# A change to a kernel

A Trainium2 kernel in Tile. Each change is traced through the code before it is run; then its result is given, and at the end why.

## The inputs

From the reference program:

~~~python
D_MODEL = 1024
BATCH = 1
SEQ = 1024
DEPTH = 1
RET_HEADS = 4
RET_DK = 256
RET_DV = 512
RET_CHUNK = 128
RET_QK_W = RET_HEADS * RET_DK
RET_V_W = RET_HEADS * RET_DV
ATT_GROUPS = ((128, 1), (512, 4), (2048, 16))
N_ATT_GROUPS = len(ATT_GROUPS)
ATT_HEADS_PER_GROUP = 4
ATT_HEAD_DIM = 128
ATT_GROUP_W = ATT_HEADS_PER_GROUP * ATT_HEAD_DIM
N_ATT_HEADS = N_ATT_GROUPS * ATT_HEADS_PER_GROUP
REL_BUCKETS = 32
REL_MAX_DIST = 2048
D_FF = 4 * D_MODEL
N_BRANCHES = 2
RMS_EPS = 1e-6
GN_EPS = 1e-5
ROPE_BASE = 10000.0
IN_SIZES = ([RET_QK_W, RET_QK_W, RET_V_W, RET_V_W]
            + [ATT_GROUP_W] * (3 * N_ATT_GROUPS)
            + [D_MODEL] * N_BRANCHES)
IN_COLS = sum(IN_SIZES)
IN_OFFSETS = [sum(IN_SIZES[:i + 1]) for i in range(len(IN_SIZES) - 1)]
kernel_name = "hybrid_retention_dilated_attn_block"
_drawn_inputs = setup_inputs
def setup_inputs(seed: int = 0) -> dict:
    key = jax.random.key(seed)
    ks = jax.random.split(key, 18)
    nrm = jax.random.normal
    f32 = jnp.float32
    return {
        "x": nrm(ks[0], (BATCH, SEQ, D_MODEL), f32),
        "c": nrm(ks[1], (BATCH, D_MODEL), f32),
        "w_ada": nrm(ks[2], (DEPTH, D_MODEL, 6 * D_MODEL), f32) * D_MODEL ** -0.5,
        "b_ada": nrm(ks[3], (DEPTH, 6 * D_MODEL), f32) * 0.02,
        "norm1_g": 1.0 + 0.02 * nrm(ks[4], (DEPTH, D_MODEL), f32),
        "w_in": nrm(ks[5], (DEPTH, D_MODEL, IN_COLS), f32) * D_MODEL ** -0.5,
        "rel_bias": nrm(ks[6], (REL_BUCKETS, N_ATT_HEADS), f32) * 0.5,
        "ret_gn_g": 1.0 + 0.02 * nrm(ks[7], (DEPTH, RET_V_W), f32),
        "ret_gn_b": 0.02 * nrm(ks[8], (DEPTH, RET_V_W), f32),
        "w_ret_out": nrm(ks[9], (DEPTH, RET_V_W, D_MODEL), f32) * RET_V_W ** -0.5,
        "w_att_out": nrm(ks[10], (DEPTH, ATT_GROUP_W, D_MODEL), f32) * ATT_GROUP_W ** -0.5,
        "w_o": nrm(ks[11], (DEPTH, D_MODEL, D_MODEL), f32) * D_MODEL ** -0.5,
        "norm2_g": 1.0 + 0.02 * nrm(ks[12], (DEPTH, D_MODEL), f32),
        "w_ff1": nrm(ks[13], (DEPTH, D_MODEL, D_FF), f32) * D_MODEL ** -0.5,
        "w_ff2": nrm(ks[14], (DEPTH, D_FF, D_MODEL), f32) * D_FF ** -0.5,
        "norm_f_g": 1.0 + 0.02 * nrm(ks[15], (D_MODEL,), f32),
    }
def setup_inputs(seed=0):
    import zlib
    import numpy as np
    out = dict(_drawn_inputs(seed))
    spreads = {}
    factors = {'norm1_g': 5.291,
     'ret_gn_g': 21.418,
     'ret_gn_b': 21.525,
     'norm2_g': 13.749,
     'norm_f_g': 21.063,
     'rel_bias': 14.762}
    for name, (base, spread) in spreads.items():
        noise = np.random.default_rng([zlib.crc32(name.encode()), seed]).standard_normal(out[name].shape)
        drawn = base * np.exp(spread * noise) if base else spread * noise
        out[name] = __import__('jax').numpy.asarray(drawn.astype(out[name].dtype))
    for name, factor in factors.items():
        out[name] = (out[name] * factor).astype(out[name].dtype)
    return out
~~~

## The kernel

This version passes the check below. Parts that the changes do not touch are left out, as marked.

~~~python
import itertools
import math
from contextlib import ExitStack
import numpy as np
import concourse.bass as bass
import concourse.tile as tile
from concourse import mybir
from concourse._compat import with_exitstack
F32 = mybir.dt.float32
F32R = mybir.dt.float32r
AF = mybir.ActivationFunctionType
ALU = mybir.AluOpType
AX = mybir.AxisListType
P = 128
# ... lines 15 to 44 left out
class Steps:
# ... lines 46 to 49 left out
    def mark(self):
        self.marks.append(sum(len(loads) for loads, _, _ in self.steps))
    def add(self, body, loads=(), manual=False):
        self.steps.append((list(loads), body, manual))
    def run(self, pre):
# ... lines 55 to 70 left out
        def prepare(s, room, only=False):
# ... lines 72 to 74 left out
            while len(results[s]) < len(loads):
# ... lines 76 to 80 left out
                elif only:
# ... lines 82 to 84 left out
                results[s].append(prep(raws.pop(state["used"])))
# ... lines 86 to 100 left out
                        done = sum(getattr(p, "weight", False) for _, p in self.steps[t][0][:len(results[t])])
                        prepare(t, room - done, t == s + 2)
                        room -= weights_of(t)
                        if len(results[t]) < len(self.steps[t][0]):
                            break
                body(*args)
@with_exitstack
def block_kernel(ctx, tc, io, stop=None, dbg=None):
    nc = tc.nc
    ctx.enter_context(tc.manual_schedule())
    def fv(t):
        return t.bitcast(F32)
    dram = ctx.enter_context(tc.tile_pool(name="dram", bufs=1, space=bass.MemoryType.DRAM))
    cst = ctx.enter_context(tc.tile_pool(name="cst", bufs=1))
    wraw = ctx.enter_context(tc.tile_pool(name="wraw", bufs=3))
    whl = ctx.enter_context(tc.tile_pool(name="whl", bufs=3))
    PS = {}
    def banks(single):
        if PS:
            PS["ctx"].close()
        PS["i"] = PS.get("i", 0) + 1
        PS["ctx"] = ExitStack()
        PS["p"] = PS["ctx"].enter_context(tc.tile_pool(name=f"psum{PS['i']}", bufs=2, space=bass.MemoryType.PSUM,
                                                       reuse_waits="tile"))
        PS["n"] = 8 if single else 4
    banks(True)
    def ps_mm(name):
        return PS["p"].tile([P, 2, 512], F32, tag="mm", bufs=2, name=name)
    def ps_s(name, shape=(P, 512)):
        return PS["p"].tile(list(shape), F32, tag="s", bufs=PS["n"], name=name)
    vec = cst.tile([P, VC_W], F32, name="vec")
    ct = cst.tile([P, CS_W], F32, name="ct")
    mods = cst.tile([P, 48], F32, name="mods")
    a1 = cst.tile([P, NK], F32, name="a1")
    a2 = cst.tile([P, NK], F32, name="a2")
    dsh = cst.tile([P, NK // 2], F32, name="dsh")
    pad = cst.tile([P, 2 * NK], F32, name="ng2")
    ng2 = pad[:, :NK]
    gnt = cst.tile([P, 64], F32, name="gnt")
    gnv = gnt[:, :32], gnt[:, 32:]
    ident = ct[:, CS_ID:CS_ID + P]
    ones = ct[:, CS_ONE:CS_ONE + 1]
    mhalf = ct[:, CS_MH:CS_MH + 8]
    SH1, SC1, G1, SH2, SC2, G2 = (8 * i for i in range(6))
    steps = Steps(nc, wraw, 3)
    def split_w(raw):
        hi = whl.tile([P, 1024], F32R, tag="wh", name=raw.name + "h")
        lo = whl.tile([P, 1024], F32R, tag="wl", name=raw.name + "l")
        nc.scalar.copy(hi, raw)
        nc.vector.tensor_sub(lo, raw, fv(hi))
        return hi, lo
    split_w.weight = True
    def mm3(outs, w, xs, first, last, skip=False):
        wh, wl = w
        for o, (xh, xl) in zip(outs, xs):
            nc.tensor.matmul(o, wl, xh, start=first, stop=False, skip_group_check=skip)
        for o, (xh, xl) in zip(outs, xs):
            nc.tensor.matmul(o, wh, xl, start=False, stop=False, skip_group_check=skip)
        for o, (xh, xl) in zip(outs, xs):
            nc.tensor.matmul(o, wh, xh, start=False, stop=last, skip_group_check=skip)
    def wk(w, k):
        return w[0][:, k * P:(k + 1) * P], w[1][:, k * P:(k + 1) * P]
    ORDER = ("11", "s1", "s3", "s2", "12", "22", "s4")
    OPERAND = {"11": "11", "12": "21", "s1": "t1", "s2": "t2", "s3": "t3", "22": "t4", "s4": "22"}
    BANK = {"11": 0, "12": 0, "s1": 1, "s4": 1, "s2": 2, "s3": 3, "22": 3}
    class Blocks:
        def __init__(self, name, operands, slots, kept, place, sums, temps, out):
# ... lines 168 to 174 stand in the diff
                b21, b22 = self.raw[q, 2][:, :512], self.raw[q, 2][:, 512:]
                if self.low and self.low[:2] == (q, {"s2": "s1", "s4": "s2"}.get(n)):
                    self.flush()
                if n[0] == "s":
                    if n == "s1":
                        self.s[q] = self.sums(f"{self.name}s{q}")
                    src = self.s[q][:, int(n == "s3")]
                    x, y = {"s1": (b21, b22), "s2": (src, b11), "s3": (b21, b11), "s4": (src, b12)}[n]
                    nc.vector.tensor_add(src, x, y)
                else:
                    src = {"11": b11, "12": b12, "22": b22}[n]
                kind = self.slots.pop(0)
                t = self.place(kind, f"{self.name}w{q}{n}")
                nc.scalar.copy(t[:, :512], src)
                self.flush()
                self.low = q, n, t, src
                self.w[q, n] = t, kind
        def flush(self):
            if self.low:
                _, _, t, src = self.low
                self.low = None
                nc.vector.tensor_sub(t[:, 512:], src, fv(t[:, :512]))
        def mm(self, q, n, ms=range(4)):
            if self.low and self.low[:2] == (q, n):
                self.flush()
            bank = BANK[n]
            ps = self.ps.setdefault(q, [None] * 4)
            if ps[bank] is None:
                ps[bank] = ps_s(f"{self.name}p{q}{bank}")
            t, kind = self.w[q, n]
            for m in ms:
                mm3([ps[bank]], (t[:, m * P:m * P + P], t[:, 512 + m * P:512 + m * P + P]), [self.x[OPERAND[n], m]],
                    m == 0 and n not in ("12", "s4", "22"), m == 3, True)
            if ms[-1] == 3 and self.kept(kind):
                self.slots.append(kind)
        def post(self, q, n):
            a, d, b, c = self.ps[q]
            if n == "11":
                self.t[q] = self.temps(f"{self.name}t{q}")
# ... lines 214 to 220 stand in the diff
            elif n == "12":
                self.out(q, "11", a)
            elif n == "22":
                self.out(q, "21", c, u)
            elif n == "s4":
                self.out(q, "12", u, d)
        def run(self, items, sums, before=lambda q, n: None, after=lambda q, n: None, ahead=()):
            items_ahead = lambda i: i + 1 < len(items) and items[i + 1][1] in ahead
            for i, (q, n) in enumerate(items):
                before(q, n)
                self.mm(q, n)
                if n in ahead:
                    self.post(q, n)
                while sums and len(self.slots) > 1:
# ... lines 235 to 241 stand in the diff
    right0 = r0.enter_context(tc.tile_pool(name="right0", bufs=1, side="right"))
    cb = right0.tile([P, 1024], F32, name="cb")
    hpool_ctx = ExitStack()
    hpool = hpool_ctx.enter_context(tc.tile_pool(name="hpool", bufs=1))
    hh = [hpool.tile([P, S], F32R, name=f"hh{k}") for k in range(NK)]
    hl = [hpool.tile([P, S], F32R, name=f"hl{k}") for k in range(NK)]
    def halves(h, l):
        return [(h[:, :512], l[:, :512]), (h[:, 512:], l[:, 512:])]
    hx = [halves(hh[k], hl[k]) for k in range(NK)]
    decay = right0.tile([P, H * C], F32, name="decay")
    cs = right0.tile([P, 2, S], F32, name="cossin")
    x_ctx = ExitStack()
    xpool = x_ctx.enter_context(tc.tile_pool(name="xpool", bufs=1, reuse_waits="tile"))
    def x4(name, dt=F32):
        return xpool.tile([P, 1024], dt, tag="x", bufs=26, name=name)
    xt = [x4(f"xt{k}") for k in range(NK)]
    rb1 = x4("rb1")
    onehot = [x4("onehot0"), x4("onehot1")]
    rows = [x4("rows"), onehot[1][:, 384:]]
    brow_d = [dram.tile([12, 384], F32, name=f"browd{g}") for g in range(3)]
    bias_d = [[dram.tile([P, 384], F32, name=f"biasd{g}_{a}") for a in range(4)] for g in range(3)]
    early = {}
    def early_load(k):
        for i in (SC1 + k, SH1 + k):
            early[i] = x4(f"em{i}")
            nc.sync.dma_start(early[i], io["w_ada"][i])
        nc.sync.dma_start(xt[k], io["xT"][k])
    def rstd_rows(acc, name, pool, meanwhile=None):
        nb = acc.shape[1] // P
        ss = ps_s(name + "ss")
        for b in range(nb):
            nc.tensor.matmul(ss[:, b:b + 1], acc[:, b * P:(b + 1) * P], ones, start=True, stop=True)
        if meanwhile:
            meanwhile()
        return rstd_of(ss[:, :nb], name, pool)
    def rstd_of(ss, name, pool):
        nb = ss.shape[1]
        rs = pool.tile([P, 8], F32, tag="rs", bufs=2, name=name + "rs")
        nc.vector.tensor_scalar(rs[:, :nb], ss, 1.0 / D, RMS_EPS, op0=ALU.mult, op1=ALU.add)
        nc.gpsimd.tensor_tensor(rs[:, :nb], rs[:, :nb], mhalf[:, :nb], op=ALU.pow)
        return rs
    def rstd_bcast(rs, b0, nb, name):
        rb = ps_s(name + "rb")
        for b in range(nb):
            nc.tensor.matmul(rb[:, b * P:(b + 1) * P], rs[:, b0 + b:b0 + b + 1].to_broadcast([P, P]),
                             ident, start=True, stop=True)
        return rb[:, :nb * P]
    bs1 = xpool.tile([P, NK], F32, name="bs1")
    rel = xpool.tile([P, 12], F32, name="rel")
    dsh1 = xpool.tile([P, NK // 2], F32, name="dsh1")
    ss1 = xpool.tile([P, NK], F32, name="ss1")
    first = {"lows": []}
    def bias_cut(t, g):
        return t[0][:, 384 * g:384 * g + 384] if g < 2 else t[1][:, :384]
    def startup(issue, prepare, limits):
        limits = iter(limits)
        first["release"] = lambda: issue(next(limits))
        crow, orow = x4("crow")[:1], x4("orow")[:1, :P]
        nc.vector.memset(rel[32:33], 1.0)
        nc.vector.memset(orow, 1.0)
        nc.sync.dma_start(crow, io["c"])
        xn = [x4(f"xn{b}") for b in range(NC)]
        for b in range(NC):
            nc.sync.dma_start(xn[b], io["x"][b])
            if b == 1:
                nc.sync.dma_start(rel[:32], io["rel_bias"])
# ... lines 308 to 334 left out
        first["lows"].pop(0)()
        mod1(1, (SH1,))
    def bias_rows(g):
# ... lines 338 to 340 left out
        nc.scalar.copy(r, ps)
# ... lines 342 to 411 left out
        shape, dt, bufs = R_SMALL[n]
# ... lines 413 to 416 left out
    yt_d = {n: dram.tile([P, 8, 512], F32, name=f"y{n}") for n in ("t1", "t2", "t3", "t4")}
    YB = ("11", "12", "21", "22")
    WN = ("11", "12", "22", "s1", "s2", "s3", "s4")
    wv_d = {n: [dram.tile([P, 1024], F32, name=f"wrv{n}{j}") for j in range(4)] for n in WN}
    ws_d = {n: [dram.tile([P, 1024], F32, name=f"wro{n}{j}") for j in range(4)] for n in WN}
    WB = {"s1": 2, "s3": 2, "11": 0, "12": 1, "22": 3}
    copies = [(d, src, n, j) for d, src in ((wv_d, "w_rv"), (ws_d, "w_ret_out"))
              for ns in (("s1", "s3"), ("11",), ("12",), ("22",)) for j in range(4) for n in ns]
    def copy_block():
        if copies:
            d, src, n, j = copies.pop(0)
            nc.sync.dma_start(d[n][j], io[src][WB[n], j])
            if n == "s3":
                quarter_sums(d, io[src], j)
    def quarter_sums(d, src, j):
        s1, s2, s3, s4 = (d[f"s{i}"][j] for i in (1, 2, 3, 4))
        def add(out, x):
            nc.gpsimd.dma_start(out, x, accum_op=ALU.add, max_dma_last_dim=8192)
        add(s1, src[3, j])
        add(s3, src[0, j])
        nc.gpsimd.dma_start(s2, s1)
        add(s2, src[0, j])
        nc.gpsimd.dma_start(s4, s2)
        add(s4, src[1, j])
# ... lines 441 to 448 left out
    def result_sums():
# ... lines 450 to 452 left out
        dma_sum(yt_d["t2"], yt_d["t1"], b22)
        dma_sum(yt_d["t4"], yt_d["t2"], b21)
# ... lines 455 to 458 left out
    def fetch(i):
# ... lines 460 to 462 left out
        elif i == 0:
# ... lines 464 to 477 left out
    def jit_qk(i):
# ... lines 479 to 484 left out
        nc.scalar.copy(t[:, 0], src)
        nc.gpsimd.tensor_sub(t[:, 1], src, fv(t[:, 0]))
        hd["j", i] = t
    def s_kt(i):
# ... lines 489 to 503 left out
        nc.scalar.copy(sm, ps[:, :C])
        nc.vector.tensor_add(sm, sm, ps[:, C:2 * C])
        nc.vector.tensor_mul(sm, sm, decay[:, h * C:(h + 1) * C])
        nc.scalar.copy(smh, sm)
# ... lines 508 to 515 left out
    def on_T(h, c):
# ... lines 517 to 522 left out
        for e in range(4):
            nc.scalar.copy(hd["on", h][e][:, c * C:(c + 1) * C], po[:, e, :])
# ... lines 525 to 535 left out
    def chunk(h, c, ahead, w=None):
# ... lines 537 to 551 left out
        if c < NC - 1:
            kh, kl = hd["k", g]
            for i in range(2):
                kv = ps_s(f"kv{h}{c}{i}")
                mm3([kv], (kh[:, i, :], kl[:, i, :]), [(vh, vl)], True, True)
                kvs.append(kv)
# ... lines 558 to 565 left out
        ahead(2)
# ... lines 567 to 574 left out
        if c < NC - 1:
            for i in range(2):
                nc.scalar.copy(sh[:, i, :], st[:, i, :])
# ... lines 578 to 606 left out
    def av_k(g, k, w):
# ... lines 608 to 621 left out
        for c in range(NC) if k == NK - 1 else ():
# ... lines 623 to 625 left out
            nc.scalar.copy(o, av[g][c])
            nc.sync.dma_start(va_d[g][c * C:(c + 1) * C], o)
    def split_first(raw):
        hi = whl.tile([P, 1024], F32R, tag="wh", name=raw.name + "h")
        lo = whl.tile([P, 1024], F32R, tag="wl", name=raw.name + "l")
        nc.scalar.copy(hi, raw)
        first["lows"].append(lambda: nc.vector.tensor_sub(lo, raw, fv(hi)))
        return hi, lo
    split_first.weight = True
    def av_first(kk):
        def body(ahead, w):
            for k in (2 * kk, 2 * kk + 1):
                if k == 0:
                    for j, rb in enumerate(first["rb"]):
                        nc.scalar.copy(rb1[:, 512 * j:512 * j + 512], rb)
                if k % 2 == 0:
                    ahead(1)
                if k + 1 < NK:
                    h1_mods(k + 1)
                    h1_scale(k + 1)
                    if first["lows"]:
                        first["lows"].pop(0)()
# ... lines 648 to 650 left out
                    elif k + 2 < NK:
# ... lines 652 to 681 left out
    for m in range(4):
# ... lines 683 to 685 left out
        XA["t4", m] = hh[2 * m][:, 512:], hl[2 * m][:, 512:]
    def sums_of_h(name):
        low = None
        for m in range(4):
# ... lines 690 to 696 left out
            elif name == "t3":
                r = e1
                nc.vector.scalar_tensor_tensor(r, e1, dsh1[:, m:m + 1], o1, op0=ALU.add, op1=ALU.subtract)
            elif name == "t2":
# ... lines 701 to 705 left out
            if name != "t4":
                t = x4(f"xa{name}{m}", F32R)
                XA[name, m] = t[:, :512], t[:, 512:]
            if low:
                nc.vector.tensor_sub(low[0], low[1], fv(low[2]))
            hi, lo = XA[name, m]
            nc.scalar.copy(hi, r)
            low = lo, r, hi
        nc.vector.tensor_sub(low[0], low[1], fv(low[2]))
    AB = {}
    ABW = io["w_av"]
    def avb_tile(n, part, name):
        if n in (2, 4, 6) or n > 11:
            return x4(name, F32R)
        return whl.tile([P, 1024], F32R, tag="w" + part, name=name)
# ... lines 721 to 730 left out
    def avb_sum(j, n):
# ... lines 732 to 734 left out
        avb_add(pairs_of(AB["s", j]), {"s1": "22", "s2": "11", "s4": "12"}[n], j)
    ABSEQ = ("11", "12", "s1", "s2", "s3", "22", "s4")
    def avb_fetch(i, j):
        n = ABSEQ[i]
        raw = AB["w", i, j] = cs[:, j] if n == "s3" else x4(f"abr{n}{j}")
        nc.sync.dma_start(pairs_of(raw), avb_src("21" if n == "s3" else "22", j))
        if n == "s3":
            avb_add(pairs_of(raw), "11", j)
    def avb_split(m, j=None):
        n = m if j is None else 2 * m + j
        sign = 1.0 if j is None else float(VPLAN[ABSEQ[m]][1])
        if j is not None and ABSEQ[m] in ("s1", "s2", "s4"):
# ... lines 747 to 756 left out
        if j is not None and ABSEQ[m] in ("s1", "s2"):
            avb_sum(j, {"s1": "s2", "s2": "s4"}[ABSEQ[m]])
# ... lines 759 to 774 left out
    def avb_post(i, p):
# ... lines 776 to 780 left out
        if n in ("11", "s2"):
            nc.scalar.copy(r1, ps)
# ... lines 783 to 788 left out
        elif n == "s3":
            nc.vector.tensor_sub(r2, r2, ps)
        elif n == "22":
# ... lines 792 to 794 left out
        blk = {"12": "11", "s4": "12", "s3": "22", "22": "21"}[n]
        c = p + 4 * (int(blk[1]) - 1)
        nc.sync.dma_start(va_d[int(blk[0])][c * C:(c + 1) * C], r1 if n == "s4" else r2)
    def av_blocks(ahead):
# ... lines 799 to 801 left out
        work = {(0, 0): [lambda: avb_split(2), lambda: avb_split(3)],
                (0, 1): [lambda: sums_of_h("t1")], (0, 2): [lambda: avb_split(2, 0)],
                (0, 3): [lambda: sums_of_h("t3")], (1, 0): [lambda: avb_split(2, 1)],
                (2, 0): [lambda: sums_of_h("t2")],
# ... lines 806 to 809 left out
                (3, 2): [lambda: sums_of_h("t4"), tables],
# ... lines 811 to 816 left out
                (5, 2): [lambda: a_load(1, 1), lambda: a_load(1, 2), lambda: BA.prep((0, "s3"))],
                (5, 3): [lambda: BA.prep((0, "s2"))]}
# ... lines 819 to 829 left out
    NA = len(PAIRS)
    OA = {}
    def a_load(q, part):
# ... lines 833 to 835 left out
        if q == 0 or q % 2 == 0 and part == 2:
            r = x4(f"wa{q}{part}")
        else:
            r = wraw.tile([P, 1024], F32, tag="raw", name=f"wa{q}{part}")
        nc.sync.dma_start(r, src[2 * i + part - 1])
        BA.raw[q, part] = r
# ... lines 842 to 849 left out
    def a_out(q, n, x, y=None):
# ... lines 851 to 858 left out
        elif pair[0] == "a" and pair[1] == 2:
# ... lines 860 to 868 left out
        if n in ("12", "21"):
            if pair[0] == "g":
                dst = gate_d[GATES[2 * pair[1] + i]]
            elif pair[0] == "a":
# ... lines 873 to 891 left out
    def queries_keys(ahead):
# ... lines 893 to 895 left out
        sums = [(q, n) for q in range(NA) for n in ORDER][4:]
        while len(BA.slots) > 1:
            BA.prep(sums.pop(0))
        def before(q, n):
            if n == ORDER[0] and q + 2 < NA:
                for part in (1, 2):
                    a_load(q + 2, part)
        turns = []
        def after(q, n):
            if n in ("s1", "s2", "12"):
# ... lines 906 to 910 left out
            if n == ORDER[-1] and PAIRS[q][0] == "r":
                while turns:
                    drain(turns.pop())
                turns.append(rotate(q))
            if q == NA - 1 and n in ("12", "s4"):
                v_load(n == "s4")
# ... lines 917 to 919 left out
        BA.run([(q, n) for q in range(NA) for n in ORDER], sums, before, after)
        while turns:
            drain(turns.pop())
        values(ahead)
    VPLAN = {"11": ("11", 1, "a"), "12": ("21", 1, "b"), "s1": ("t1", 1, "c"), "s2": ("t2", -1, "a"),
             "s3": ("t3", -1, "a"), "22": ("t4", -1, "a"), "s4": ("22", 1, "c")}
    VSEQ = [(hp, n) for hp in range(2) for n in VPLAN]
    V = {"post": []}
    def v_place(i, part, j):
        name = f"vw{part}{i}{j}"
        return whl.tile([P, 1024], F32R, tag="w" + part, name=name) if i % 3 == 1 and i < 13 else x4(name, F32R)
# ... lines 931 to 935 left out
    def v_w(i, j):
# ... lines 937 to 939 left out
        V["low", i, j] = lo, hi, sign
    def v_low(i, j):
        lo, hi, sign = V.pop(("low", i, j))
# ... lines 943 to 956 left out
    def v_post(i, p):
# ... lines 958 to 962 left out
        if n in ("11", "s2"):
            nc.scalar.copy(r1, ps)
# ... lines 965 to 969 left out
        if n != "s4" and i > len(VSEQ) - 4:
            t = x4(f"vo{i}{p}", F32R).rearrange("p (a b) -> p a b", a=2)
        elif n != "s4":
# ... lines 973 to 976 left out
        else:
            src, dst = {"12": (r1, r1), "s3": (r2, r2), "s4": (r1, r2)}[n]
            (nc.vector.tensor_sub if n == "s3" else nc.vector.tensor_add)(dst, src, ps)
            nc.scalar.copy(t[:, 0], dst)
            nc.vector.tensor_sub(t[:, 1], dst, fv(t[:, 0]))
        blk = {"12": "11", "s4": "12", "s3": "22", "22": "21"}[n]
        nc.sync.dma_start(v_d[2 * hp + int(blk[0]) - 1][:, p + 4 * (int(blk[1]) - 1)], fv(t))
    def values(ahead):
# ... lines 985 to 987 left out
        for i, (hp, n) in enumerate(VSEQ):
            if i + 2 <= last:
                v_load(i + 2)
            for p in range(4):
                v_mm(i, p)
                if V["post"]:
                    v_post(*V["post"].pop())
                V["post"].append((i, p))
# ... lines 996 to 1007 left out
                if i == last - 1 and p == 3:
                    ahead(2)
# ... lines 1010 to 1013 left out
        v_post(*V["post"].pop())
# ... lines 1015 to 1021 left out
    steps.add(av_blocks, manual=True)
    steps.add(queries_keys, manual=True)
    later_mods = [G1 + k for k in range(NK)] + [SH2 + k for k in range(NK)] + \
                 [SC2 + k for k in range(NK)] + [G2 + k for k in range(NK)]
    for h in range(H):
        for c in range(NC):
            steps.add((lambda h, c: lambda ahead, *w: chunk(h, c, ahead, *w))(h, c),
# ... lines 1029 to 1099 left out
    def k_split(pair, g, a, ps):
        hi, lo = ring(f"kh{pair}{g}{a}"), ring(f"kl{pair}{g}{a}")
        src, h_, l_ = by_blocks(ps, g), shaped(hi, g), shaped(lo, g)
        nc.scalar.copy(h_, src)
        nc.vector.tensor_sub(l_, src, fv(h_))
        A["k", g, a] = (hi, lo)
    def scores_gen(pair, g, a):
# ... lines 1107 to 1110 left out
        for bank in SB[g]:
# ... lines 1112 to 1114 left out
            for blk in bank:
# ... lines 1116 to 1118 left out
                cols.append((col, n))
                col += n
            n = cols[0][1]
            if all(x[1] == n for x in cols):
# ... lines 1123 to 1125 left out
                elif g == 1:
# ... lines 1127 to 1137 left out
    def scores_end(pair, g, a):
# ... lines 1139 to 1142 left out
        elif g == 1:
# ... lines 1144 to 1154 left out
    def v_rows(pair, g, j):
# ... lines 1156 to 1158 left out
        elif g == 1:
# ... lines 1160 to 1171 left out
    def v_split(pair, g):
        for j in range(2):
            lo = A["l", g, j]
            hi = v_tile(pair, g, j, "vh")
            nc.scalar.copy(hi, fv(lo))
# ... lines 1177 to 1183 left out
    def natural(t, g, x):
        if g == 0:
            ap = [[x, P], [P * x, 8], [1, x]]
        elif g == 1:
# ... lines 1188 to 1235 left out
    PT = {
# ... lines 1237 to 1241 left out
    def pv_tr(pair, g, a, bank):
# ... lines 1243 to 1249 left out
        nc.scalar.copy(ph[:, :n], pt[:, :n])
        nc.vector.tensor_sub(pl[:, :n], pt[:, :n], fv(ph[:, :n]))
        return ph, pl
    def pv_mm(g, a, bank, pt, acc, seen):
        ph, pl = pt
        runs = []
        for i, (q, half, k) in enumerate(bank):
            if runs and runs[-1][2] == k and q == runs[-1][1] + runs[-1][3] and q % 4 != 0:
                runs[-1][3] += 1
            else:
                runs.append([i, q, k, 1])
# ... lines 1261 to 1270 left out
    def pv_end(pair, g, a, acc):
        f = flat(acc)
        sumt = A["P", 0, a][:, :1024]
        if g == 0:
            nc.scalar.copy(sumt, f)
# ... lines 1276 to 1279 left out
        if g == 2:
# ... lines 1281 to 1283 left out
            nc.scalar.copy(ah, sumt)
            nc.vector.tensor_sub(al, sumt, fv(ah))
            A["att", h] = (ah, al)
    def pv(pair, *groups):
        items = [(g, a, bank) for g in groups for a in range(2) for bank in PT[g]]
        accs = {}
        queue = []
        def mm(g, a, bank, pt):
            if (g, a) not in accs:
                accs[g, a] = (ps_mm(f"pv{pair}{g}{a}"), set())
            pv_mm(g, a, bank, pt, *accs[g, a])
            if bank is PT[g][-1]:
                pv_end(pair, g, a, accs[g, a][0])
                return True
            return False
        for item in items:
            if item[2] is PT[item[0]][0]:
                del A["scaled", item[0], item[1]]
            queue.append((*item, pv_tr(pair, *item)))
            yield item is items[2]
            if len(queue) == 3:
                yield mm(*queue.pop(0))
        for item in queue:
            yield mm(*item)
# ... lines 1308 to 1319 left out
    def att_step(pair, i):
        g, a = combos[i]
        def body(*args):
# ... lines 1323 to 1329 left out
            elif pair == 0:
# ... lines 1331 to 1350 left out
    def cover_step(pair, n):
        i = COVER[pair][n]
        def body(*args):
# ... lines 1354 to 1363 left out
            elif n == 1:
                drain(at(gen, 4, lambda: v_split(pair, 0)))
            elif n == 2:
# ... lines 1367 to 1389 left out
    G = {}
    gate_ctx = ExitStack()
    mh_ctx = ExitStack()
    def gate_step(w):
# ... lines 1394 to 1398 left out
        G["p"] = gate_ctx.enter_context(tc.tile_pool(name="gates", bufs=1, side="right", reuse_waits="tile"))
        t = G["p"].tile([P, S], F32, tag="g1", bufs=8, name="g11")
        nc.scalar.activation(t, flat(ps), AF.Sigmoid)
        G[1, 1] = t
# ... lines 1403 to 1406 left out
        G[b, j] = G["p"].tile([P, S], F32, tag=f"g{b}", bufs=8, name=f"g{b}{j}")
        nc.sync.dma_start(G[b, j], gate_d[8 * b + j])
    steps.add(gate_step, [wsplit(io["w_gate"][len(COVER[0] + COVER[1])])])
    def open_mh():
        hpool_ctx.close()
        G["mh"] = mh_ctx.enter_context(tc.tile_pool(name="mh", bufs=1, reuse_waits="tile"))
        nc.vector.scalar_tensor_tensor(a2, mods[:, SC2:SC2 + NK], 1.0, vec[:, VC_N2:VC_N2 + NK],
                                       op0=ALU.add, op1=ALU.mult)
        G["mp"] = mh_ctx.enter_context(tc.tile_pool(name="mp", bufs=1, reuse_waits="tile"))
        sh = mods[:, SH2:SH2 + NK].rearrange("p (m j) -> p m j", j=2)
        nc.vector.tensor_sub(dsh, sh[:, :, 0], sh[:, :, 1])
    def mh(name):
        return G["mh"].tile([P, 512], F32R, tag="mh", bufs=32, name=name)
# ... lines 1420 to 1446 left out
    RPLAN = {"11": ("11", -1, "a"), "s1": ("t1", 1, "c"), "s2": ("t2", 1, "a"), "s4": ("22", 1, "c"),
             "s3": ("t3", -1, "a"), "12": ("21", 1, "b"), "22": ("t4", -1, "a")}
    RSEQ = [(n, c) for n in RPLAN for c in range(2)]
    Q = {"ps": {}, "post": [], "last": [], "todo": []}
    def r_x_load(i):
# ... lines 1452 to 1454 left out
        for m in range(4):
            Q["x", i, m] = mh(f"rl{i}{m}")
            nc.sync.dma_start(fv(Q["x", i, m]), src[:, 4 * c + m])
    def r_x(i, j):
        for m in (2 * j, 2 * j + 1):
            lo, hi, sign = Q["x", i, m], mh(f"rh{i}{m}"), float(RPLAN[RSEQ[i][0]][1])
# ... lines 1461 to 1463 left out
    def r_low(*now):
        Q["last"].append(now)
# ... lines 1466 to 1484 left out
    def r_place(i, part, s):
        name = f"rw{part}{i}{s}"
        if i == 0:
            return G["p"].tile([P, 1024], F32R, tag="g0", bufs=8, name=name)
        if i % 3 == 1:
            return whl.tile([P, 1024], F32R, tag="w" + part, name=name)
        return A["r1"].tile([P, 1024], F32R, tag="att", bufs=8, name=name)
    def r_w(i, s):
        lo, hi = Q["w", i, s], r_place(i, "h", s)
        nc.scalar.copy(hi, fv(lo))
# ... lines 1495 to 1506 left out
    def r_post(n, p):
# ... lines 1508 to 1515 left out
        dst = {"11": e[:, :512], "12": e[:, :512], "s2": e[:, 512:], "s4": e[:, 512:]}.get(n)
        if n[0] == "s" and n in ("s1", "s3"):
            dst = o[:, 512:]
        if n in ("11", "s1", "s2"):
            nc.scalar.copy(dst, ps)
        else:
            (nc.vector.tensor_add if n == "12" else nc.vector.tensor_sub)(dst, dst, ps)
    def r_gate_load(blk):
        for j in range(2):
            t = G["mp"].tile([P, 2, 512], F32, tag="rl", bufs=2, name=f"ga{blk}{j}")
# ... lines 1526 to 1540 left out
    def r_split(blk, p):
# ... lines 1542 to 1546 left out
        else:
            hi, lo = mh(f"mh{i}{hf}"), mh(f"ml{i}{hf}")
        nc.scalar.copy(hi, m)
        nc.vector.tensor_sub(lo, m, fv(hi))
        G["m", i, hf] = hi, lo
    DONE = {"s4": "12", "s3": "22", "12": "11"}
    def ret_out(ahead):
# ... lines 1554 to 1556 left out
        for i, (n, c) in enumerate(RSEQ):
# ... lines 1558 to 1564 left out
            for p in range(4):
                r_mm(i, p)
                if Q["post"]:
                    r_post(*Q["post"].pop())
                if c == 1:
                    Q["post"].append((n, p))
                if p < 2 and i + 1 < len(RSEQ):
                    r_w(i + 1, p)
                elif p > 1 and i + 2 < len(RSEQ):
# ... lines 1574 to 1578 left out
                if i == len(RSEQ) - 1:
# ... lines 1580 to 1584 left out
                    if p == 1:
                        ahead(1)
# ... lines 1587 to 1594 left out
    steps.add(ret_out, manual=True)
# ... lines 1596 to 1599 left out
    def norm_acc(x, f, key, pool):
        n = x.shape[1]
        if f == 0:
            acc = pool.tile([P, 512], F32, tag="nacc", bufs=2, name=f"acc{key}")[:, :n]
            nc.scalar.activation(acc, x, AF.Square)
            G["acc", key] = acc
        else:
            sq = pool.tile([P, 512], F32, tag="nsq", bufs=2, name=f"sq{key}{f}")[:, :n]
            nc.scalar.activation(sq, x, AF.Square)
            (nc.vector if f == 7 else nc.gpsimd).tensor_add(G["acc", key], G["acc", key], sq)
    def wo_step(hf, f):
        def body(w):
            if hf == 0 and f < 4:
                r_split("12", f)
                r_split("22", f)
            if hf == 0 and 0 < f < 5:
                w1_load((f - 1) % 2, 1 + (f - 1) // 2)
            if (hf, f) in EARLY:
                BF.prep(*EARLY[hf, f])
            if hf == 1 and f in (5, 6):
                w1_load(2, f - 4)
            hs = slice(512 * hf, 512 * hf + 512)
            ps = ps_s(f"wo{hf}{f}")
            ks = (0, 2, 4, 6, 1, 3, 5, 7)
            for k in ks:
                mm3([ps], wk(w, k), [G["m", k, hf]], k == 0, k == 7)
            if hf == 1 and f == 0:
                G["rs"] = rstd_rows(G["acc", "n20"], "n20", G["mp"])
            if hf == 1 and f == 1:
                G["rb"] = rstd_bcast(G["rs"], 0, 4, "n20")
            if hf == 1 and 1 < f < 7:
                h2_first(((0, 1), (2,), (3, 4), (5,), (6, 7))[f - 2])
            x = G["x1", f][:, hs]
            nc.vector.scalar_tensor_tensor(x, ps, mods[:, G1 + f:G1 + f + 1], x, op0=ALU.mult, op1=ALU.add)
            nc.sync.dma_start(x1_d[f][:, hs], x)
            norm_acc(x, f, f"n2{hf}", G["mp"])
        return body
    x1_d = [dram.tile([P, S], F32, name=f"x1d{f}") for f in range(8)]
    X = {}
    EARLY = {(0, 4): ((0, "11"), (1, "11")), (0, 5): ((0, "12"), (1, "12")), (0, 6): ((0, "s1"), (0, "s3")),
             (0, 7): ((1, "s1"), (1, "s3")), (1, 0): ((0, "s2"), (0, "s4")), (1, 1): ((1, "s2"), (1, "s4")),
             (1, 6): ((0, "22"),), (1, 7): ((1, "22"),)}
    def h2_first(ks):
        def low():
            k, t, lo, hi = G.pop("h2low")
            nc.vector.scalar_tensor_tensor(lo, t, mods[:, SH2 + k:SH2 + k + 1], fv(hi), op0=ALU.add, op1=ALU.subtract)
        for k in ks:
            t = G["x1", k][:, :512]
            nc.vector.scalar_tensor_tensor(t, t, a2[:, k:k + 1], G["rb"], op0=ALU.mult, op1=ALU.mult)
            hi, lo = mh(f"h2h{k}"), mh(f"h2l{k}")
            nc.scalar.activation(hi, t, AF.Identity, bias=mods[:, SH2 + k:SH2 + k + 1])
            X[("11", "21")[k % 2], k // 2] = (hi, lo)
            if "h2low" in G:
                low()
            G["h2low"] = (k, t, lo, hi)
        if ks[-1] == NK - 1:
            low()
    for hf in range(2):
        for f in range(8):
            steps.add(wo_step(hf, f), [wsplit(io["w_o"][f])])
    steps.mark()
    M = {}
    NQ = DFF // 256
    NS = 3
    a_d = {t: dram.tile([P, S], F32, name=f"ad{t}") for t in range(8 * NS, 2 * NQ)}
    xs_d = [dram.tile([P, 7, 4, 512], F32, name=f"xsd{c}") for c in range(NS)]
    def w1_load(q, part):
        if q < 2:
            t = G["p"].tile([P, 1024], F32, tag="g1", bufs=8, name=f"w1r{q}{part}")
        elif q < 3:
            t = wraw.tile([P, 1024], F32, tag="raw", name=f"w1r{q}{part}")
        else:
            t = G["p"].tile([P, 1024], F32, tag="g0", bufs=8, name=f"w1r{q}{part}")
        nc.sync.dma_start(t, io["w_ff1"][2 * q + part - 1])
        BF.raw[q, part] = t
    def f_place(kind, name):
        if kind[:3] == "att":
            return A["r1"].tile([P, 1024], F32R, tag="att", bufs=8, name=name)
        if kind == "g1":
            return G["p"].tile([P, 1024], F32R, tag="g1", bufs=8, name=name)
        return whl.tile([P, 1024], F32R, tag=kind, name=name)
# ... lines 1681 to 1687 stand in the diff
        i, t = int(n[0]) - 1, int(n[1]) - 1
        o = M["out", q][i][:, 512 * t:512 * t + 512]
        if y is None:
            nc.scalar.activation(o, x, AF.Relu)
        else:
            (nc.vector.tensor_add if n == "12" else nc.vector.tensor_sub)(o, x, y)
            nc.scalar.activation(o, o, AF.Relu)
        nc.scalar.activation(o, o, AF.Square)
        if n in ("12", "21"):
            r = M["out", q][i]
            if q >= 4 * NS:
                nc.sync.dma_start(a_d[2 * q + i], r)
            elif i == 0:
                nc.sync.dma_start(xs_d[q // 4][:, 0, q % 4], r[:, :512])
            else:
                nc.sync.dma_start(xs_d[q // 4][:, 1:3, q % 4], r.rearrange("p (t x) -> p t x", t=2))
    def a_sums(q, part):
        e, o = M["out", q]
        r = A["r1"].tile([P, 2, 512], F32, tag="att", bufs=8, name=f"as{q}{part}")
        if part == 0:
            nc.vector.tensor_sub(r[:, 0], e[:, :512], e[:, 512:])
            nc.vector.scalar_tensor_tensor(r[:, 1], r[:, 0], -1.0, o[:, 512:], op0=ALU.mult, op1=ALU.subtract)
            M["t2", q] = r[:, 1]
        else:
            nc.vector.tensor_sub(r[:, 0], o[:, 512:], e[:, 512:])
            nc.vector.scalar_tensor_tensor(r[:, 1], M.pop(("t2", q)), -1.0, o[:, :512], op0=ALU.mult,
                                           op1=ALU.subtract)
        nc.sync.dma_start(xs_d[q // 4][:, 3 + 2 * part:5 + 2 * part, q % 4], r)
    BF = Blocks("f", X, ["g1"] * 4 + ["att*"] * 4 + ["att"] * 2 + ["att*"] * 2 + ["wh", "wl"] * 3,
                lambda kind: kind in ("att", "wh", "wl"), f_place, f_sums, f_temps, f_out)
    def x_split(name, m, src, pool, tag, bufs, k=None):
        if tag == "mh":
            hi, lo = mh(f"x{name}{m}h"), mh(f"x{name}{m}l")
        else:
            t = pool.tile([P, 1024], F32R, tag=tag, bufs=bufs, name=f"x{name}{m}")
            hi, lo = t[:, :512], t[:, 512:]
        X[name, m] = hi, lo
        if k is None:
            nc.scalar.copy(hi, src)
            return lambda: nc.vector.tensor_sub(lo, src, fv(hi))
        sh = mods[:, SH2 + k:SH2 + k + 1]
        nc.scalar.activation(hi, src, AF.Identity, bias=sh)
        return lambda: nc.vector.scalar_tensor_tensor(lo, src, sh, fv(hi), op0=ALU.add, op1=ALU.subtract)
    def ff1(ahead):
        def t_(k, half):
            return G["x1", k][:, 512 * half:512 * half + 512]
        def norm(k):
            t = t_(k, 1)
            nc.vector.scalar_tensor_tensor(t, t, a2[:, k:k + 1], G["rb"], op0=ALU.mult, op1=ALU.mult)
        BF.mm(0, "11", range(3))
        G["rs"] = rstd_rows(G["acc", "n21"], "n21", G["mp"], lambda: BF.prep((2, "11"), (2, "s1")))
        BF.mm(0, "11", range(3, 4))
        BF.post(0, "11")
        BF.mm(1, "11", range(2))
        G["rb"] = rstd_bcast(G["rs"], 0, 4, "n21")
        BF.mm(1, "11", range(2, 4))
        BF.post(1, "11")
        BF.prep((2, "s3"))
        BF.mm(0, "12")
        BF.mm(1, "12")
        low = None
        for m in range(4):
            norm(2 * m)
            t1 = t_(2 * m, 0)
            nc.vector.tensor_sub(t1, t1, t_(2 * m, 1))
            if low:
                low()
            low = x_split("t1", m, t1, None, "mh", 32)
        norm(1)
# ... lines 1757 to 1820 stand in the diff
                a_sums(*late[q, n])
            if q == NQ - 2 and n in ("12", "22"):
                b_raw(0, "11", int(n == "22"))
            if q == NQ - 1:
                second_ahead(n)
        BF.run(items, sums[3:], before, after, ("s2",))
        x1_load(6, x1_d)
        x1_load(7, x1_d)
        b_x(1, 0)
        b_x(1, 1)
    PLAN = {"11": (0, "a", "11", 1), "s1": (3, "c", "22", -1), "s2": (4, "a", "12", 1), "s4": (2, "c", "12", 1),
            "s3": (5, "a", "22", -1), "12": (1, "b", "11", 1), "22": (6, "a", "21", -1)}
    SEQ = [(c, n) for c in range(NS) for n in PLAN]
    RAWS = [dict(zip(("11", "21", "22", "12"), t)) for t in
            (("raw raw", "raw rl", "rl wh", "wl wh"), ("wl wl", "wh raw", "raw raw", "rl rl"),
             ("wh wh", "wl wl", "wl wh", "rl rl"))]
    B = {"low": [], "ps": {}, "post": []}
    def b_tiles(name):
        return (G["p"].tile([P, S], F32R, tag="g1", bufs=8, name=name + "h"),
                A["r1"].tile([P, S], F32R, tag="att", bufs=8, name=name + "l"))
    def b_raw(c, b, s):
        tag = RAWS[c][b].split()[s]
        pool = {"raw": wraw, "rl": G["mp"]}.get(tag, whl)
        t = pool.tile([P, 1024], F32, tag=tag, bufs=2 if tag == "rl" else 3, name=f"w2r{c}{b}{s}")
        nc.sync.dma_start(t, io["w_ff2s"][(4 * c + ("11", "12", "21", "22").index(b)) * 2 + s])
        B[c, b, s] = t
    def b_flush():
        if B["low"]:
            lo, src, hi = B["low"].pop()
            nc.vector.tensor_sub(lo, src, fv(hi))
    def b_split(hi, lo, src):
        nc.scalar.copy(hi, src)
        b_flush()
        B["low"].append((lo, src, hi))
    def b_load(i):
        for j in range(2):
            if i < len(SEQ):
                c, n = SEQ[i]
                src = xs_d[c][:, PLAN[n][0], 2 * j:2 * j + 2].rearrange("p m x -> p (m x)")
            else:
                src = a_d[8 * NS + 2 * (i - len(SEQ)) + j]
            lo = A["r1"].tile([P, S], F32R, tag="att", bufs=8, name=f"b{i}{j}l")
            nc.sync.dma_start(fv(lo), src)
            B["x", i, j] = lo
    def b_x(i, j):
        lo = B["x", i, j]
        hi = G["p"].tile([P, S], F32R, tag="g1", bufs=8, name=f"b{i}{j}h")
        b_split(hi, lo, fv(lo))
        if i < len(SEQ):
            B["x", i, j] = [(hi[:, 512 * m:512 * m + 512], lo[:, 512 * m:512 * m + 512]) for m in range(2)]
        else:
            M["a", 8 * NS + 2 * (i - len(SEQ)) + j] = hi, lo
    def b_w(i, p):
        c, n = SEQ[i]
        b11, b12, b21, b22 = (B[c, b, p // 2][:, 512 * (p % 2):512 * (p % 2) + 512] if (c, b, p // 2) in B else None
                              for b in ("11", "12", "21", "22"))
        if n == "s1":
            B["s", p] = G["mh"].tile([P, 512], F32, tag="mh", bufs=32, name=f"w2s{c}{p}")
        if n == "s3":
            src = b21
            nc.vector.tensor_add(src, b21, b11)
        elif n[0] == "s":
            src = B["s", p]
            nc.vector.tensor_add(src, *{"s1": (b21, b22), "s2": (src, b11), "s4": (src, b12)}[n])
        else:
            src = {"11": b11, "12": b12, "22": b22}[n]
        hi, lo = mh(f"w2h{i}{p}"), mh(f"w2l{i}{p}")
# ... lines 1888 to 1904 left out
    def second_ahead(n):
# ... lines 1906 to 1909 left out
        elif n == "s1":
# ... lines 1911 to 1914 left out
        elif n == "s3":
# ... lines 1916 to 1918 left out
        elif n == "12":
            for p in range(4):
                b_w(1, p)
        elif n == "22":
            b_load(1)
    def ff2_blocks(ahead):
        for i, (c, n) in enumerate(SEQ):
# ... lines 1926 to 1931 left out
            if c + 1 < NS:
                for b in {"s3": ("11", "21"), "12": ("12",), "22": ("22",)}.get(n, ()):
# ... lines 1934 to 1937 left out
            for p in range(4):
# ... lines 1939 to 1943 left out
                if B["post"]:
                    b_post(*B["post"].pop())
                B["post"].append((i, p))
                if i == len(SEQ) - 1 and p == 1:
                    b_flush()
                    ahead(1)
        b_flush()
        b_post(*B["post"].pop())
    def a_prep(t):
        def prep(raw):
            hi, lo = b_tiles(f"a{t}")
            nc.scalar.copy(hi, raw)
# ... lines 1956 to 1971 left out
    def last_prep(j):
        def prep(raw):
            for f in range(2):
                src = raw[:, 512 * f:512 * f + 512]
                hi, lo = mh(f"wlh{j}{f}"), mh(f"wll{j}{f}")
                nc.scalar.copy(hi, src)
# ... lines 1978 to 1980 left out
    def ff2_last(r, j):
        t0, n = RUNS[r]
        hs = slice(t0, t0 + n)
        def body():
            for i in (2 * j, 2 * j + 1):
# ... lines 1986 to 1991 left out
                norm_acc(x, i, f"nf{r}", G["mp"])
# ... lines 1993 to 2009 left out
    def fin_rows(r):
        G["rs", r] = rstd_rows(G["acc", f"nf{r}"], f"nf{r}", G["mp"])
# ... lines 2012 to 2024 left out
    def staging(r, i):
        n = RUNS[r][1]
        if n == 512:
            t = G["mp"].tile([P, 1024], F32, tag="rl", bufs=2, name=f"out{r}{i}")
        else:
            t = G["mh"].tile([P, 512], F32, tag="mh", bufs=32, name=f"out{r}{i}")
        return t.rearrange("p (f t) -> p f t", f=2)
    nff = DFF // P
    steps.add(ff1, manual=True)
    steps.add(ff2_blocks, manual=True)
# ... lines 2035 to 2142 left out
def kernel(**inputs):
# ... lines 2144 to 2148 left out
    for name, a in packed.items():
# ... lines 2150 to 2157 left out
~~~

## The check

Each version is built for the chip and then run in the instruction-level simulator with its race detector on. The run must end, and the outputs must be finite and agree with the reference within bounds. A version can fail by a data race, a semaphore race, a deadlock, NaN or inf, wrong values, a read of memory that it has not written, or a refusal by the build. The simulator fills memory that was never written with NaN and refuses most reads of bytes that still belong to an earlier tile. Tile gives a tile its slot at its first write; tiles of one tag take their slots in the order in which the code first writes them, while other ready work may be reordered; a deadlock over slots is found when the kernel is built. The race detector takes semaphore waits and drains, with what follows from them, as order. Queue order serves between TensorE's matmuls and transposes, except in the row-tile case below; on another engine it does not order a compute instruction's write after an earlier compute instruction's read, whatever the distance. It also counts as data races, when nothing orders them, two engines on one PSUM bank and 32-partition quadrant, reads included; two matmuls from different row tiles of one tiling mode into one bank and quadrant; and two Pool instructions in which different Q7 cores both read or both write the same 16 partitions, the cores being counted from each operand's start partition. A wait on an engine's compute instruction covers its earlier compute instructions. Most reads of SBUF or PSUM bytes last written under another tensor's name are refused, padding included.

## Change 1, to the kernel above

~~~diff
--- before.py
+++ after.py
@@ -168,7 +168,7 @@
             self.name, self.x, self.slots, self.kept = name, operands, slots, kept
             self.place, self.sums, self.temps, self.out = place, sums, temps, out
             self.raw, self.w, self.ps, self.t, self.s = {}, {}, {}, {}, {}
-            self.low = None
+            self.low, self.held = None, set()
         def prep(self, *items):
             for q, n in items:
                 b11, b12 = self.raw[q, 1][:, :512], self.raw[q, 1][:, 512:]
@@ -214,7 +214,14 @@
                 nc.scalar.copy(self.t[q][0], a)
                 return
             u, v = self.t[q]
-            if n == "s2":
+            if n == "s1":
+                nc.scalar.copy(v, d)
+                self.held.add(q)
+            elif n == "s2" and q in self.held:
+                nc.vector.tensor_sub(u, u, b)
+                nc.vector.tensor_add(v, v, u)
+                self.out(q, "22", c, v)
+            elif n == "s2":
                 nc.vector.tensor_sub(u, u, b)
                 nc.vector.tensor_sub(v, c, u)
                 self.out(q, "22", v, d)
@@ -235,7 +242,7 @@
                     self.prep(sums.pop(0))
                 if not items_ahead(i):
                     self.flush()
-                if n not in ahead:
+                if n not in ahead and n != "s1":
                     self.post(q, n)
                 after(q, n)
     r0 = ExitStack()
@@ -1681,7 +1688,8 @@
     def f_sums(name):
         return G["mp"].tile([P, 2, 512], F32, tag="rl", bufs=2, name=name)
     def f_temps(name):
-        return [G["mp"].tile([P, 512], F32, tag=t, bufs=2, name=name + t) for t in ("nsq", "h2t")]
+        tags = ("nacc", "nacc") if name == "ft2" else ("nsq", "h2t")
+        return [G["mp"].tile([P, 512], F32, tag=t, bufs=2, name=name + t) for t in tags]
     def f_out(q, n, x, y=None):
         if ("out", q) not in M:
             M["out", q] = [G["p"].tile([P, S], F32, tag="g0", bufs=8, name=f"a{2 * q + i}") for i in range(2)]
@@ -1757,64 +1765,67 @@
         low()
         BF.mm(0, "s1")
         BF.mm(1, "s1")
-        lows = []
         for m in range(4):
             if m > 0:
                 norm(2 * m + 1)
-            lows.append(x_split("22", m, t_(2 * m + 1, 1), None, "mh", 32, 2 * m + 1))
+                low()
+            low = x_split("22", m, t_(2 * m + 1, 1), None, "mh", 32, 2 * m + 1)
+            if m % 2 == 0:
+                BF.post(m // 2, "s1")
+        for q in range(2):
+            BF.mm(q, "s4")
+        for m in range(4):
             t3 = t_(2 * m, 1)
             nc.vector.scalar_tensor_tensor(t3, t3, dsh[:, m:m + 1], t_(2 * m + 1, 1), op0=ALU.add, op1=ALU.subtract)
-            if m > 0:
-                low()
+            low()
             low = x_split("t3", m, t3, G["p"], "g1", 8)
-        def t2(m):
+        for q in range(2):
+            BF.mm(q, "s3")
+        for m in range(4):
             k = 2 * m + 1
             t = t_(k, 1)
-            lows[m]()
             nc.vector.scalar_tensor_tensor(t, t, mods[:, SH2 + k:SH2 + k + 1], t_(2 * m, 0), op0=ALU.add, op1=ALU.add)
-            return x_split("t2", m, t, G["p"], "g1", 8)
-        for m in range(4):
-            l = t2(m)
             low()
-            low = l
-            if m == 0:
-                BF.mm(0, "s3")
-                BF.mm(1, "s3")
-        low()
-        BF.mm(0, "s2")
-        BF.mm(1, "s2")
+            low = x_split("t2", m, t, G["p"], "g1", 8)
+        for q in range(2):
+            BF.mm(q, "s2")
         def t4(m):
             k = 2 * m + 1
             t = t_(k, 0)
             nc.vector.scalar_tensor_tensor(t, t, mods[:, SH2 + k:SH2 + k + 1], t_(k, 1), op0=ALU.add, op1=ALU.subtract)
             return x_split("t4", m, t, A["r1"], "att", 8)
-        low = t4(0)
+        l = t4(0)
+        low()
         BF.post(0, "s2")
+        l()
+        low = t4(1)
+        l = t4(2)
         low()
-        low = t4(1)
+        BF.post(0, "12")
         BF.post(1, "s2")
+        l()
+        low = t4(3)
+        BF.post(0, "s4")
         low()
-        low = t4(2)
-        l = t4(3)
-        low()
-        l()
+        BF.post(1, "12")
+        BF.post(1, "s4")
         for k in range(NK):
             del G["x1", k]
-        for q in (3, 4):
-            for part in (1, 2):
-                w1_load(q, part)
-        for q in range(2):
-            BF.post(q, "12")
+        for part in (1, 2):
+            w1_load(3, part)
         sums = [(q, n) for q in range(2, NQ) for n in ORDER]
-        items = [(q, n) for n in ("s4", "22") for q in range(2)] + sums
+        items = sums[:2] + [(0, "22"), (1, "22")] + sums[2:]
         def before(q, n):
+            if (q, n) == (2, "22"):
+                for part in (1, 2):
+                    w1_load(4, part)
             if q > 2 and n == ORDER[0] and q + 2 < NQ:
                 for part in (1, 2):
                     w1_load(q + 2, part)
             if q == NQ - 1 and n in ("s2", "12"):
                 for f in range(3):
                     x1_load(f + 3 * (n == "12"), x1_d)
-        late = {(0, "22"): (0, 0), (1, "22"): (1, 0), (2, "11"): (0, 1), (2, "12"): (1, 1)}
+        late = {(0, "22"): (0, 0), (1, "22"): (1, 0), (2, "s2"): (0, 1), (2, "12"): (1, 1)}
         late.update({(q + 1, n): (q, part) for q in range(2, 4 * NS) for part, n in enumerate(("11", "s1"))})
         def after(q, n):
             if (q, n) in late:
~~~

### Trace

1. The hunks, in order.
- `Blocks.__init__`: adds the set `self.held`. No memory.
- `post`: a new `"s1"` branch copies PSUM bank `d` into temp `v`. A held `"s2"` branch forms `v + u` and calls `out(q, "22", c, v)`.
- `run`: skips `post` for `"s1"`.
- `f_temps`: `ft2` takes both temps from tag `nacc` (bufs 2) instead of `nsq` and `h2t`.
- `ff1`: the splits "22", "t3" and "t2" become three loops, followed by `mm` of s4, s3 and s2. The `low()` calls move. Posts "12" and "s4" of q=0,1 move among the t4 splits. `w1_load(4)` moves to (2,"22"). `items` and `late` are reordered. Tags touched include `mh`, `g1`, `att`, `g0`, `wh`, `wl`, PSUM `s`.

2. Algebra of the held branch. Given two operands, `f_out` subtracts for every n except "12". Before the change, `v = c - u` and the output is `v - d = c - u - d`. After it, `v = d`, then `v = d + u`, and the output is `c - v = c - d - u`, the same value. `d` must hold s1 alone when copied: `BF.post(0,"s1")` at m=0 and `BF.post(1,"s1")` at m=2 both precede `BF.mm(q,"s4")`. `c` must hold s3 alone at post "s2": (0,"22") and (1,"22") are issued later, in `run`. The copy is ScalarE from PSUM to SBUF and `c - v` has one PSUM input, so both operands are legal.

3. Accumulating s4 after the copy. `mm` passes `start` false for "s4", into bank 1. The Trainium skill, "PSUM — Partial Sum Buffer", states that only TensorE changes the written-bits, so the s1 bits are still set and s4 adds onto s1. `u + d` at post "s4" is then right. Only q=0,1 enter `held`, because `run` now skips "s1"; that post had no branch before.

4. Writers of the low halves. `x_split` issues only the `hi` write and returns a lambda. `lo` is written only when that lambda is called. The "22" loop by hand:
- The `low()` in front of `BF.mm(0,"s1")` finishes t1, m=3.
- m=0: `low = x_split("22",0,...)` writes `x220h`, and `x220l` is pending.
- m=1: `norm(3)`, then `low()` writes `x220l`; `x221l` is pending.
- m=2: `low()` writes `x221l`.
- m=3: `low()` writes `x222l`, then `low = x_split("22",3,...)` writes `x223h` and leaves `x223l` pending.
The next lines are `for q in range(2): BF.mm(q, "s4")`. `OPERAND["s4"]` is "22", and `ms` is `range(4)`. At m=3, `mm3` issues `nc.tensor.matmul(o, wh, xl, ...)` with `xl = x223l`. Does anything write `x223l` first? The `flush()` in `mm` serves only `self.low`, the weight tile. The pending `low()` is called in the t3 loop at m=0, after both s4 products have been traced. Dependencies follow trace order, so that write is ordered after the read. The matmul reads an `mh` tile, [128, 512] in F32R, that has had no write under its name.

5. The same question for t3. The loop calls `low()` before each split, so after m=3 `xt33[:, :512]` is written and `xt33[:, 512:]` is pending. `BF.mm(q,"s3")` follows at once and reads `X["t3",3]`. The old code ran `low()` at m=0 of the t2 loop before these two `mm` calls, and that order is gone. The `g1` slot held an earlier tile, so bytes 2048 to 4095 of each partition are still foreign. This is a second unwritten read.

6. The same for t2. After m=3, `xt23[:, 512:]` is pending. The `low()` that stood before `BF.mm(0,"s2")` is removed, and the call now comes after `l = t4(0)`. `BF.mm(q,"s2")` reads the unwritten half, a third instance.

7. Sources of the lambdas. The last "22" lambda reads `t_(7,1)`, which the t2 loop overwrites only at its m=3. The t3 lambdas read `t_(2m,1)`, which is not rewritten. The last t2 lambda reads `t_(7,1)`, and `t4(0)` writes `t_(1,0)`. In the t4 chain, `l()` finishes m=0, `low()` m=1, `l()` m=2 and `low()` m=3, all before `run`. No source is spoiled.

8. PSUM count, tag `s`. With eight slots, the live tiles at s2 are banks 0, 1, 3, 2 for two q, which makes 8. `rb` is last read by `norm(7)`, before s3 needs new banks. After posts "12" and "s4" only the two `c` banks stay live, so q=2's four banks fit.

9. Temps. `u` of q=0,1 holds both `nsq` slots until post "22". (2,"11") now comes first and writes `ft2`'s `u`, which takes `nacc`. The last readers of `nacc` are the `rstd_rows` matmuls of n20 and n21, already issued. `ft3` returns to `nsq` after (1,"22"). Other users of `h2t`, if any, are in lines left out.

10. Weight slots. After the early preps the list is [wl]; s4 and s2 of q=0 each return `att`, giving [wl, att, att].
- (2,11) returns wh and preps (2,s2) on wl, (2,12) on att, (2,22) on att.
- (2,s1) preps (2,s4) on wh.
- (0,22) preps (3,11) on wl, and raw 3 is loaded by then.
- (1,22) preps (3,s1) on wh; (2,s3) preps (3,s3); (2,s2) preps (3,s2).
- (3,11) preps (4,11), and raw 4 was loaded at (2,22).
No key is missing.

11. Tag `att`, 8 slots. At `a_sums(0,1)` after (2,s2) the holders are four t4 tiles, two weights and two `r` tiles, so all 8. The new `r` waits for `mm(2,"12")`, whose weight is already split and whose bank is open, so the slot frees without a cycle.

12. Tag `g0`, 8 slots. Out tiles of q=0,1 (4), raw 3 (2) and out q=2 (2) make 8 at (2,12). Raw 4 comes after `a_sums(0,1)` and `a_sums(1,1)` release four slots. The allocation of `x1` is left out.

13. Weighing. Steps 2, 3 and 7 to 12 close. Steps 4 to 6 each give a matmul that reads a low half whose only write is traced after it, which holds on every schedule. The first met is `BF.mm(0,"s4")` at m=3 reading `x223l`. The Trainium skill does not say how the build treats a tile read before its first write, so a refusal there remains possible. On the printed lines the forecast is a read of memory that is unwritten or still another tile's.

Verdict before the run: it reads memory that it has not written, or goes out of bounds (chance of passing: 3 in 100).

### Result

The version read memory that it had not written, or went out of bounds.

~~~text
RuntimeError: Attempt to read data for sbuf tensor x223l_13119 (id: 1602) accessed memory that's potentially conflicting with
  - mh71_12410 (line 1426, id: 1499)
~~~

## Trying a fix

Step 4 found this fault: `x223l` is the low half of `x_split("22", 3, ...)`, read by `BF.mm(q, "s4")` before its `low()`, in an `mh` slot last held by `mh71`. Steps 5 and 6 name the same slip at s3 and s2, mended too.

~~~diff
--- before.py
+++ after.py
@@ -1773,4 +1773,5 @@
             if m % 2 == 0:
                 BF.post(m // 2, "s1")
+        low()
         for q in range(2):
             BF.mm(q, "s4")
@@ -1778,6 +1779,8 @@
             t3 = t_(2 * m, 1)
             nc.vector.scalar_tensor_tensor(t3, t3, dsh[:, m:m + 1], t_(2 * m + 1, 1), op0=ALU.add, op1=ALU.subtract)
-            low()
+            if m > 0:
+                low()
             low = x_split("t3", m, t3, G["p"], "g1", 8)
+        low()
         for q in range(2):
             BF.mm(q, "s3")
@@ -1786,6 +1789,8 @@
             t = t_(k, 1)
             nc.vector.scalar_tensor_tensor(t, t, mods[:, SH2 + k:SH2 + k + 1], t_(2 * m, 0), op0=ALU.add, op1=ALU.add)
-            low()
+            if m > 0:
+                low()
             low = x_split("t2", m, t, G["p"], "g1", 8)
+        low()
         for q in range(2):
             BF.mm(q, "s2")
@@ -1796,5 +1801,4 @@
             return x_split("t4", m, t, A["r1"], "att", 8)
         l = t4(0)
-        low()
         BF.post(0, "s2")
         l()
~~~

Each of the last low halves of "22", "t3" and "t2" is now written once, before the products that read it, and the guards, with the `low()` after `l = t4(0)` removed, keep every pending call single. Sources are still intact at the earlier calls, and no tile or first-write order is added. The counts come out at eight or fewer, so a pass is likely. Chance of passing: 85 in 100.

The patched version passed the check.

The run confirms that the last "22" half, left unwritten, was the fault that stopped this version; the patched version was not run on a chip. The patch cures the fault and keeps the change. The s3 and s2 hunks were not tested alone. The patch gives up tracing the next loop's first VectorE operation, or `t4(0)`, ahead of each pending `low()`; by the code, moving each product pair behind that call would also mend the fault.

## Why change 1 failed

The rule comes from the code: `x_split` writes only `hi` and returns a lambda, so `lo` is written only when that lambda is called, and dependencies follow trace order.

The old code was protected because the s4 products were issued inside `run`, after every `lows[m]()`. Its s3 products stood behind the `low()` at m=0 of the t2 loop, and its s2 products behind the `low()` after that loop.

A chip would be harmed too (not run): by the code, the product would take other bytes in place of the low half.

The trace in hindsight. Step 4 decided it: it followed the pending lambda to the tensor that the message names.

Steps 5 and 6 named the same fault for `xt33` and `xt23`; no run shows those two alone, and the patched version mends them together with the first. Step 13's doubt is settled: the build did not refuse the read, and the simulator did. Step 8 assumed eight PSUM slots, and steps 9, 11 and 12 rested partly on left-out lines. The patched version keeps those tags and it passed.

To carry over. When reads are moved around a helper that returns a deferred write, as `x_split` does, follow each pending call by hand, the last trip of each loop above all, and confirm that it is made before the first instruction that reads what it writes.
